# A change to a kernel

A Trainium2 kernel in raw Bass. Each change is traced through the code before it is run; then its result is given, and at the end why.

## The inputs

From the reference program:

~~~python
D_MODEL = 1024
BATCH = 1
SEQ = 256
DEPTH = 2
N_MEM = 256
MIX_HALF = D_MODEL // 2
A_HEADS = 4
A_HEAD_DIM = MIX_HALF // A_HEADS
DILATED_GROUPS = ((128, 1), (512, 4), (2048, 16))
PAD_MULTIPLE = 2048
RG_WIDTH = MIX_HALF
RG_BLOCKS = 4
RG_BLOCK_DIM = RG_WIDTH // RG_BLOCKS
RG_C = 8.0
CONV_WIDTH = 4
POOL_WINDOWS = (2, 4, 8, 16)
POOL_GROUP_DIM = D_MODEL // len(POOL_WINDOWS)
XA_HEADS = 4
XA_HEAD_DIM = D_MODEL // XA_HEADS
D_FF = 4 * D_MODEL
IN_COLS = 3 * MIX_HALF + 2 * RG_WIDTH
N_EVEN = (DEPTH + 1) // 2
N_ODD = DEPTH // 2
EPS = 1e-6
MEM_LEN = 256
HEAD_DIM = 64
N_CONV_GROUPS = 6
CONV_CH = N_CONV_GROUPS * HEAD_DIM
CONV_WIDTH_2 = 31
N_Q_HEADS = 6
N_KV_HEADS = 2
SWA_Q = N_Q_HEADS * HEAD_DIM
SWA_KV = N_KV_HEADS * HEAD_DIM
WINDOW = 128
BLOCK = 128
N_MEM_HEADS = 4
MEM_W = N_MEM_HEADS * HEAD_DIM
D_MIX = CONV_CH + SWA_Q + MEM_W
D_IN = 2 * CONV_CH + SWA_Q + 2 * SWA_KV + MEM_W
D_FF_2 = 2816
ROPE_THETA = 10000.0
_drawn_inputs = setup_inputs
def setup_inputs(seed=0):
    out = dict(first_inputs(seed))
    for name, value in second_inputs(seed + 1).items():
        if name != "x":
            out[name + "_2"] = value
    return out
def setup_inputs(seed=0):
    import zlib
    import numpy as np
    out = dict(_drawn_inputs(seed))
    spreads = {}
    factors = {'mem_norm_g': 8.0,
     'mix_norm_g': 4.711,
     'xattn_norm_g': 8.0,
     'ev_q_norm_g': 8.0,
     'ev_k_norm_g': 8.0,
     'ev_gate_a_b': 8.0,
     'ev_gate_x_b': 8.0,
     'xa_q_norm_g': 8.0,
     'xa_k_norm_g': 8.0,
     'ffn1_norm_2': 5.941,
     'mix_norm_2': 5.474,
     'conv_b_2': 3.491,
     'conv_ln_g_2': 18.051,
     'conv_ln_b_2': 21.975,
     'swa_q_norm_2': 8.0,
     'swa_k_norm_2': 8.0,
     'swa_sinks_2': 32.4,
     'mem_norm_2': 8.0,
     'mem_q_norm_2': 8.0,
     'mem_k_norm_2': 8.0,
     'ffn2_norm_2': 6.538}
    for name, (base, spread) in spreads.items():
        noise = np.random.default_rng([zlib.crc32(name.encode()), seed]).standard_normal(out[name].shape)
        drawn = base * np.exp(spread * noise) if base else spread * noise
        out[name] = __import__('jax').numpy.asarray(drawn.astype(out[name].dtype))
    for name, factor in factors.items():
        out[name] = (out[name] * factor).astype(out[name].dtype)
    return out
~~~

## The kernel

This version passes the check below. Parts that the changes do not touch are left out, as marked.

~~~python
from contextlib import ExitStack
import itertools
import concourse.bass as bass
from concourse import mybir
import numpy as np
F32, F32R, BF16, I32 = mybir.dt.float32, mybir.dt.float32r, mybir.dt.bfloat16, mybir.dt.int32
ACT, ALU, AX = mybir.ActivationFunctionType, mybir.AluOpType, mybir.AxisListType
P = 128
S, D = 256, 1024
NT, KC = S // P, D // P
EPS = 1e-6
UNIT = 2048
# ... lines 13 to 17 left out
HALVES = (slice(0, S), slice(S, 2 * S))
def _columns(widths):
    at, out = 0, {}
    for name, w in widths:
        out[name] = slice(at, at + w)
# ... lines 23 to 33 left out
MS, RX, MM, RM, EM, EMM = (slice(a, a + 2) for a in (0, 2, 4, 6, 8, 10))
MSJ, RJ = slice(12, 14), slice(14, 16)
HEADS = 16
SOFT = 48
POSF = slice(80, 82)
WH = 10
W_NM, W_DEN, W_SINK, W_NSINK, W_VAR = 96, 116, 136, 148, slice(154, 156)
# ... lines 41 to 61 left out
    def at(self, name, *key):
        signal = "vector_step" if name in VECTOR_STEPS else name
        return self.sem(signal), self.known[name, key] if self.known else 1
class Buffers:
    def __init__(self, nc, ctx):
# ... lines 67 to 73 left out
        self.xT = sb("xT", [P, KC, 2, S], F32R)
# ... lines 75 to 77 left out
        self.hT = sb("hT", [P, 32, 2, S], F32R)
# ... lines 79 to 91 left out
        self.ps = ctx.enter_context(nc.psum_tensor("ps", [P, 8, 512], F32))
    def raw(self, u, cs):
        return self.came[:, u % LOW_SLOTS, cs]
    def lo(self, u, cs):
        return self.w_lo[:, u % LOW_SLOTS, cs]
    def hi(self, u, cs):
        return self.w_hi[:, u % SLOTS, cs]
# ... lines 99 to 127 left out
        place, at = ((5, P * j) if j < 8 else (15, 512 + P * (j - 8)) if j < 12 else ((j - 12) // 2, 768 + P * (j % 2)))
# ... lines 129 to 155 left out
        if l is None:
            return self.slot2(10).rearrange("p a (k n) -> p (a k) n", k=4), self.slot2(12).rearrange(
                "p a (k n) -> p (a k) n", k=4)
        return (self.tmp[:, 4 * j:4 * j + 4, :].rearrange("p a (k n) -> p (a k) n", k=2) for j in range(2))
U_XR, U_G, U_QK, U_V, U_WO = 0, 2, 4, 8, 17
U_KEYS, U_VALUES = ((10, 14), (63, 65)), ((12, 13, 16, 25), (67, 68, 69, 74))
U_POOL, U_Q, U_O, U_FF = 62, (21, 70), (26, 75), (30, 79)
U_LAYER, PER_LAYER = 111, 79
L_FFA, L_CONV, L_QK, L_MQ, L_MK, L_MV, L_WO, L_FFB = 0, 33, 36, 38, 40, 41, 42, 46
N_UNITS = U_LAYER + 2 * PER_LAYER
NARROW = frozenset(U_LAYER + PER_LAYER * l + L_MQ + i for l in range(2) for i in range(2))
def prepared(upto):
    return min(upto + (upto >= AHEAD_FROM), N_UNITS - 1)
def width(u):
    return PARTIAL if u in NARROW else UNIT
def chunks_left(f):
    if f in ("xat0", "mlp0", "xat1", "mlp1") or f[:4] == "ffn2":
        return (7,)
    return (7,) if f == "out" else ()
def in_one(f, oc):
    return f == "ffn2_1" and oc == KC - 1
def seen(tag, t):
    return t + 1 if tag == "at0" else NT
def turned_column(tag, mm, t):
    return mm * S + t * P - (P if tag == "at0" and mm else 0)
def even_heads(b):
    qt, kt, vb = b.quad(6), b.quad(4), b.arena[:, 7, :]
    return [dict(q=[qt[:, h, :]], k=[kt[:, h, :]], neg=b.neg_b[:, 0, :], cnt=True,
                 v=lambda mm, cc, h=h: vb[:, mm * 512 + h * P:mm * 512 + h * P + P],
                 place=[(0, P, (h % 2) * S)], bank=2 + h // 2, open=(h % 2 == 0),
                 close=(slice(3 + h, 5 + h), 2) if h % 2 else None) for h in range(4)]
SWA, MEM = range(0, 6), range(6, 10)
class Window:
    def __init__(self, b):
        flat = b.flat2(2)
        self.q = flat[:, 0:768].rearrange("p (k n) -> p k n", k=3)
        self.k = flat[:, 768:1024]
        self.mq = flat[:, 1280:1792].rearrange("p (k n) -> p k n", k=2)
        self.mk = b.arena[:, 15, 0:512].rearrange("p (k n) -> p k n", k=2)
        self.v = b.arena[:, 4, 0:260].rearrange("p (t h c) -> p t h c", t=NT, c=65)
        self.mv = b.arena[:, 4, 260:780].rearrange("p (t h c) -> p t h c", t=NT, c=65)
        self.mk_rows = b.arena[:, 6, 0:512].rearrange("p (t n) -> p t n", t=NT)
        self.mk_junk = b.arena[:, 6, 512:1024].rearrange("p (t n) -> p t n", t=NT)
        self.p = [b.arena[:, a, :].rearrange("p (t s n) -> p t s n", t=NT, s=2) for a in (7, 13)]
        self.pt = [b.arena[:, a, :].rearrange("p (s n) -> p s n", s=2) for a in (8, 14)]
        self.banks = (slice(0, 2), slice(2, 4))
    def scores(self, b, pair, t):
        at, n = t * P * self.tiles(pair, 0), P * self.tiles(pair, t)
        return b.ps[:, 2 * (pair % 2):2 * (pair % 2) + 2, at:at + n]
    def tiles(self, pair, t):
        return t + 1 if pair < 3 else NT
    def column(self, pair, mm, t):
        return P * (2 * mm + t) - (P if pair < 3 and mm else 0)
    def width(self, pair):
        return 3 * P if pair < 3 else 4 * P
def window_rows(b, heads):
    if heads == SWA:
        at, dst = b.ps[:, 6:8, 0:390], b.arena[:, 9, 0:768]
    else:
        at, dst = b.ps[:, 2:4, 0:260], b.arena[:, 10, 512:1024]
    return at.rearrange("p t (h c) -> p t h c", c=65), dst.rearrange("p (t n) -> p t n", t=NT)
def conv_views(b):
    z6 = b.flat2(9)[:, 0:1536].rearrange("p (k n) -> p k n", k=6)
    yp = b.arena[:, 11, 0:3 * 286].rearrange("p (k n) -> p k n", k=3)
    ya, yc, lt = (b.arena[:, a, 0:768].rearrange("p (k n) -> p k n", k=3) for a in (11, 12, 14))
    return z6, yp, ya, yc, lt
HALF_ROWS = (slice(0, 64), slice(64, 128))
SHIFTS, SHARED = 16, 4
VECTOR_TAPS = 2 * (SHIFTS - SHARED)
def pair_rows(b):
    return b.pairs.rearrange("p (k g n) -> p k g n", k=3, g=2)
def shared_sums(b):
    return b.ff[:, 0:2, :]
def by_parity(ap):
    return ap.rearrange("p (n q) -> p q n", q=2)
def tensor_program(nc, b, M):
    pe, ps, at, mark = nc.tensor, b.ps, M.at, M.mark
    ident = b.c("ident")
    def tile(out, u, j, src, k, first, last):
        cs = slice(j * P, j * P + P)
# ... lines 236 to 260 stand in the diff
        out = b.pair(bank)
        for k in range(KC):
            if of is not None:
                pe.wait_ge(*at("xlo", of, k))
            for h in range(2):
                last = tile(out[:, h, :], u, 2 * k + h, b.xT, k, k == 0 and h == 0, k == KC - 1 and h == 1)
        last.then_inc(*mark("unit", u))
    def rows_part(u, out, t, src, ks, pitch, off, first, last_k):
        ts, n = slice(t * P, t * P + P), out.shape[-1]
        for j, k in enumerate(ks):
            cs = slice(off + j * pitch, off + j * pitch + n)
            h, l = src[:, k, 0, ts], src[:, k, 1, ts]
            pe.matmul(out, h, b.hi(u, cs), start=(first and j == 0), stop=False)
            pe.matmul(out, h, b.lo(u, cs), start=False, stop=False)
            last = pe.matmul(out, l, b.hi(u, cs), start=False, stop=(last_k and j == len(ks) - 1))
        return last
    def rows_units(u0, banks, src, halves, n, per_unit, between=None):
        for i, k in enumerate(range(0, KC, per_unit)):
            u, ks = u0 + i, list(range(k, k + per_unit))
            if between:
                between(k)
            pe.wait_ge(*at("lo", u))
            for t in range(NT):
                for h in range(halves):
                    last = rows_part(u, ps[:, banks[t][h], 0:n], t, src, ks, halves * n, h * n, k == 0, k + per_unit == KC)
                if t == 0 and k + per_unit == KC:
                    last.then_inc(*mark("tile0", u))
            last.then_inc(*mark("unit", u))
    def value_unit(u, bank):
        pe.wait_ge(*at("lo", u))
        for t in range(NT):
            last = rows_part(u, ps[:, bank, HALVES[t]], t, b.memT, list(range(KC)), S, 0, t == 0, t == 1)
        last.then_inc(*mark("unit", u))
    def out_projection(u0, f, order, wait_chunk, before=None, first_banks=range(4)):
        for i, ks in enumerate(order):
            u = u0 + i
            pe.wait_ge(*at("lo", u))
            if i < 3:
                for j, k in enumerate(ks):
                    wait_chunk(k)
                    for bk in first_banks if i + j == 0 else range(4):
                        out = b.pair(4 + bk)
                        if before:
                            before(k, bk)
                        for h in range(2):
                            last = tile(out[:, h, :], u, 8 * j + 2 * bk + h, b.xT, k, i + j + h == 0, False)
            else:
                for k in ks:
                    wait_chunk(k)
                for bk in range(4):
                    out = b.pair(4 + bk)
                    for h in range(2):
                        for j, k in enumerate(ks):
                            last = tile(out[:, h, :], u, 8 * j + 2 * bk + h, b.xT, k, False, j == 1 and h == 1)
                    if bk < 3:
                        last.then_inc(*mark("xo", f, bk))
            last.then_inc(*mark("unit", u))
    def column_sums(name, src, bank, at_col=0):
        for t in range(NT):
            last = pe.matmul(ps[:, bank, at_col + t:at_col + t + 1], src[:, t * P:t * P + P], b.c("ones")[:, 0:1],
                             start=True, stop=True)
        last.then_inc(*mark("csum", name))
    def stream_sums(f, bank):
        rest = chunks_left(f)
        pe.wait_ge(*(at("sqsum_x0") if f == "x0" else at("sqsum", f, KC - 1 - len(rest))))
        if rest:
            pe.wait_ge(*at("sq", f, KC - 1))
        srcs = [b.acc()] + [b.sq(c) for c in rest]
        for t in range(NT):
            for n, src in enumerate(srcs):
                last = pe.matmul(ps[:, bank, t:t + 1], src[:, t * P:t * P + P], b.c("ones")[:, 0:1], start=(n == 0),
                                 stop=(n == len(srcs) - 1))
        last.then_inc(*mark("csum", f))
    def memory_sums(tag, bank):
        pe.wait_ge(*at("sqsum_m", tag))
        column_sums(tag, b.acc_m(), bank)
    def spread(f, bank):
        pe.wait_ge(*at("diag", f))
        n = 2 if f == "ffn1_1" else 1
        pe.matmul(ps[:, bank, 0:n * S], b.c("ones"), b.ff[:, 2:2 + n, :].rearrange("p a n -> p (a n)"), start=True,
                  stop=True).then_inc(*mark("spread", f))
    def chunk_transposes(bank, rows, n):
        for j in range(n):
            last = pe.transpose(ps[:, bank, j * P:j * P + P], rows[:, j * P:(j + 1) * P], ident)
        return last
    def key_columns(l, pair, banks, order=(0, 1), between=None):
        tag = f"xk{l}{pair}"
        for t in order:
            pe.wait_ge(*at("hrow", tag, t))
            if between and t == order[1]:
                between()
            chunk_transposes(banks[t], b.k_rows(pair)[:, t, :], 4).then_inc(*mark("ctr", tag, t))
    def scores(tag, i, hd, bank):
        masked = hd.get("neg") is not None
        for t in range(NT):
            n = P * seen(tag, t)
            out = ps[:, bank, t * S:t * S + n]
            if masked:
                pe.matmul(out, b.ident_b[:, :], hd["neg"][:, t * S:t * S + n], start=True, stop=False)
            for j, (q, k) in enumerate(zip(hd["q"], hd["k"])):
                last = pe.matmul(out, q[:, t * P:t * P + P], k[:, 0:n], start=(j == 0 and not masked),
                                 stop=(j == len(hd["q"]) - 1))
        last.then_inc(*mark("sc", tag, i))
    def turned(tag, i, bank):
        pb = b.pb(tag)[:, (i % 2) * 512:(i % 2) * 512 + 512].rearrange("p (t n) -> p t n", t=NT)
        pe.wait_ge(*at("pn", tag, i))
        for t in range(NT):
            for mm in range(seen(tag, t)):
                c = turned_column(tag, mm, t)
                last = pe.transpose(ps[:, bank, c:c + P], pb[:, t, mm * P:mm * P + P], ident)
        last.then_inc(*mark("pt", tag, i))
    def product(tag, i, hd, bank):
        ptb = b.ptb(tag)[:, (i % 2) * 512:(i % 2) * 512 + 512]
        pe.wait_ge(*at("ptc", tag, i))
        for cc, (p0, p1, off) in enumerate(hd["place"]):
            for mm in range(NT):
                t0 = mm if tag == "at0" else 0
                c, n = turned_column(tag, mm, t0), S - t0 * P
                last = pe.matmul(ps[p0:p1, bank, off + t0 * P:off + S], hd["v"](mm, cc), ptb[:, c:c + n],
                                 start=(mm == 0), stop=(mm == NT - 1))
        last.then_inc(*mark("pv", tag, i))
    def feed_forward(f, u, gated, after_first, after_second, in_down=None):
        n = FF2_UPS if gated else FF1_UPS
        if gated:
            for j in range(n):
                for i in range(2):
                    v, bank = u + 2 * j + i, 4 * (j % 2) + 2 * i
                    if j >= 2:
                        pe.wait_ge(*(at("u32", f, j - 2) if i else at("z", f, j - 2)))
                    if j == 1 and i == 1:
                        pe.wait_ge(*at("factor", f))
                    up_unit(v, bank, f if v == u else None)
                    if j == 0:
                        (after_second if i else after_first)()
        else:
            for j in range(n):
                if j >= 2:
                    pe.wait_ge(*at("z", f, j - 2))
                up_unit(u + j, 2 * (j % 2), f if j == 0 else None)
                if j == 0:
                    after_first()
                if j == 1:
                    after_second()
        v = u + (2 * n if gated else n)
        per_out, at_tile = 2 * n, 0
        for oc in range(KC):
# ... lines 407 to 426 stand in the diff
    def nothing():
        pass
    def start_unit(u, bank):
        for k in range(KC):
            if k % 4 == 0:
                pe.wait_ge(*at("lo_half", u, k // 4))
            if u == U_XR:
                pe.wait_ge(*at("xlo", "x0", k))
            for h in range(2):
                last = tile(b.pair(bank)[:, h, :], u, 2 * k + h, b.xT, k, k + h == 0, k == KC - 1 and h == 1)
        last.then_inc(*mark("unit", u))
    def idle_zeros(n):
        zeros = b.arena[:, 15, 0:512].bitcast(BF16)
        pe.wait_ge(*at("idle_zeros"))
        for i in range(n):
            pe.matmul(ps[:, 7, :], zeros[:, 0:P], zeros[:, 0:512], start=True, stop=True)
    idle_zeros(20)
    start_unit(U_XR, 0)
    start_unit(U_XR + 1, 1)
    pe.wait_ge(*at("d_ident"))
    stream_sums("x0", 4)
    head_unit(U_G, 2)
    spread("x0", 4)
    head_unit(U_G + 1, 3)
    pe.wait_ge(*at("factor", "x0"))
    def memory_sums_in_0(k):
        if k == 4:
            pe.wait_ge(*at("scaled", "xr", 0))
            memory_sums("mem1", 0)
    rows_units(U_QK, ((4, 5), (6, 7)), b.xT, 2, 512, 2, memory_sums_in_0)
    pe.wait_ge(*at("ms_m", "mem1"))
    pe.wait_ge(*at("conv", 3))
    pe.wait_ge(*at("d_gates"))
    gw = b.par[:, 0:1024].rearrange("p (g n) -> p g n", g=8)
    def gates(g):
        for ch in range(4):
            last = pe.matmul(ps[:, 2 + ch // 2, HALVES[ch % 2]], gw[:, 4 * g + ch, :], b.quad(2)[:, ch, :], start=True,
                             stop=True)
        last.then_inc(*mark("gmm", g))
    pe.wait_ge(*at("scaled", "gate", 1))
    gates(0)
    rows_units(U_V, ((0,), (1,)), b.xT, 1, 512, 4)
    pe.wait_ge(*at("sig", 0))
    gates(1)
    for name, off, bank in (("k", 512, 6), ("q", 0, 4)):
        for t in range(NT):
            pe.wait_ge(*at("hrow", "qk", t))
            if name == "k" and t == 0:
                pe.wait_ge(*at("hrow", "qk", 1))
            chunk_transposes(bank + t, b.slot2(10)[:, t, off:off + 512], 4).then_inc(*mark("ctr", name, t))
    def keys_pair(l, pair, banks):
        rows_units(U_KEYS[l][pair], ((banks[0],), (banks[1],)), b.memT, 1, 512, 4)
    pe.wait_ge(*at("vcopy", "at0", 1))
    keys_pair(0, 0, (0, 1))
    at0 = even_heads(b)
    pe.wait_ge(*at("mask"))
    pe.wait_ge(*at("col", "q", 1))
    pe.wait_ge(*at("kcol", "k", 1))
    scores("at0", 0, at0[0], 4)
    scores("at0", 1, at0[1], 5)
    value_unit(U_VALUES[0][0], 6)
    turned("at0", 0, 4)
    pe.wait_ge(*at("hrow", "xk00", 1))
    scores("at0", 2, at0[2], 0)
    value_unit(U_VALUES[0][1], 7)
    pe.wait_ge(*at("sig", 1))
    product("at0", 0, at0[0], 2)
    turned("at0", 1, 1)
    scores("at0", 3, at0[3], 5)
    pe.wait_ge(*at("vxcopy", 0, 0))
    pe.wait_ge(*at("vxcopy", 0, 1))
    u = U_KEYS[0][1]
    pe.wait_ge(*at("lo", u))
    for t in range(NT):
        last = rows_part(u, ps[:, 6 + t, :], t, b.memT, [0, 1, 2, 3], 512, 0, True, False)
    last.then_inc(*mark("unit", u))
    product("at0", 1, at0[1], 2)
    turned("at0", 2, 0)
    pe.wait_ge(*at("lo", u + 1))
    for t in range(NT):
        last = rows_part(u + 1, ps[:, 6 + t, :], t, b.memT, [4, 5, 6, 7], 512, 0, False, True)
# ... lines 508 to 528 left out
        tag, heads, bank, uq = f"xa{l}", cross_heads(l), (2, 3, 0, 1), U_Q[l]
# ... lines 530 to 580 left out
    pe.wait_ge(*at("lo", U_POOL))
    for g in range(4):
        for j in range(2):
            pe.wait_ge(*at("xlo", "mix1", 2 * g + j))
        for t in range(NT):
            ts, out = slice(t * P, t * P + P), ps[:, 2 * t + g // 2, HALVES[g % 2]]
            for j in range(2):
                h, l = b.xT[:, 2 * g + j, 0, ts], b.xT[:, 2 * g + j, 1, ts]
                cs = slice((2 * g + j) * S, (2 * g + j) * S + S)
                pe.matmul(out, h, b.hi(U_POOL, cs), start=(j == 0), stop=False)
                pe.matmul(out, h, b.lo(U_POOL, cs), start=False, stop=False)
                last = pe.matmul(out, l, b.hi(U_POOL, cs), start=False, stop=(j == 1))
# ... lines 593 to 598 left out
    for kc in range(KC):
        bank, off, g = kc // 2, (kc % 2) * S, kc // 2
        pe.matmul(ps[:, bank, off:off + S], b.slot2(6)[:, 0, kc * P:kc * P + P], am[:, 0, g, :], start=True, stop=False)
        last = pe.matmul(ps[:, bank, off + P:off + S], b.slot2(6)[:, 1, kc * P:kc * P + P], am[:, 1, g, P:S],
                         start=False, stop=True)
        if kc % 2:
# ... lines 605 to 620 left out
    for l in range(2):
        u0 = U_LAYER + PER_LAYER * l
        fa, mx, fb = f"ffn1_{l}", f"mix_{l}", f"ffn2_{l}"
        W = Window(b)
# ... lines 625 to 640 left out
        rows_units(u0 + L_QK, ((5,), (6,)), b.xT, 1, 512, 4)
        pe.wait_ge(*at("factor", mx))
        rows_units(u0 + L_MQ, ((7,), (4,)), b.xT, 1, 384, 4)
# ... lines 644 to 647 left out
        pe.wait_ge(*at("lo", u0 + L_MK))
# ... lines 649 to 655 left out
        pe.wait_ge(*at("lo", u0 + L_MV))
        pe.wait_ge(*at("hrow", f"qk{l}", 1))
        memory_tile(u0 + L_MV, 0, 6)
        def window_scores(i):
# ... lines 660 to 664 left out
            for t in range(NT):
                out, n, ts = W.scores(b, i, t), P * W.tiles(i, t), slice(t * P, t * P + P)
# ... lines 667 to 691 left out
        def third_channel(n):
            for _ in range(n):
# ... lines 694 to 696 left out
                first, end = s + g == (0 if k == 2 else SHIFTS - SHARED), (s, g) == (SHIFTS - 1, 1)
                if k == 2 and first:
                    pe.wait_ge(*at("second", l))
                    pe.wait_ge(*at("d_taps", l))
                if k == 0 and first:
# ... lines 702 to 706 left out
                i = pe.matmul(ps[:, 4, c:c + P], b.taps_of(k, s, g), yt[:, k, g, s:s + P], start=(first and k != 1),
# ... lines 708 to 774 left out
        def chunk(k):
            if k in (0, 3):
                pe.wait_ge(*at("olo", tag, 2 * k))
            elif k >= 5:
# ... lines 779 to 798 left out
def down_ends(gated):
    per_out = 2 * (FF2_UPS if gated else FF1_UPS)
    ends = {((i + 1) * per_out - 1) // 16: i for i in range(KC)}
    return [ends.get(d) for d in range(per_out // 2)]
def out_ready(M, f, u, gated, i):
    per_out = 2 * (FF2_UPS if gated else FF1_UPS)
    tiles = (i + 1) * per_out
    first = u + (2 * FF2_UPS if gated else FF1_UPS)
    return M.at("oc", f, i) if tiles % 16 else M.at("unit", first + tiles // 16 - 1)
def scalar_program(nc, b, M, d):
    act, ps, at, mark, landed = nc.scalar, b.ps, M.at, M.mark, M.landed
    done_units = [0]
    def highs(upto):
        while done_units[0] <= prepared(upto):
# ... lines 813 to 816 left out
            act.activation(b.hi(u, slice(0, width(u))), b.raw(u, slice(0, width(u))), ACT.Copy).then_inc(*mark("hi", u))
# ... lines 818 to 820 left out
    def x_high(f, c):
        act.activation(b.xT[:, c, 0, :], b.x[:, c, :], ACT.Copy, scale=gain_of(f)[:, c:c + 1]).then_inc(*mark("xhi", f, c))
# ... lines 823 to 855 left out
    def second_half(u, tmp, bank, name, j, free=None):
# ... lines 857 to 873 left out
    def exponentials(tag, i, bank, factors=None, sink=None):
        s = i % 2
        src = ps[:, bank, :].rearrange("p (t n) -> p t n", t=NT)
# ... lines 877 to 881 left out
        for t in range(NT):
            n = P * seen(tag, t)
            e = act.activation(pb[:, t, 0:n], src[:, t, 0:n], ACT.Exp, bias=b.stat[:, at0 + t:at0 + t + 1],
# ... lines 885 to 897 left out
    def head_high(tag, i, ks, bank, free):
# ... lines 899 to 901 left out
        act.activation(b.xT[:, ks, 0, :], ps[:, bank, 0:n * S].rearrange("p (k n) -> p k n", k=n),
# ... lines 903 to 915 left out
    def memory_high(tag, src, c):
        act.activation(b.memT[:, c, 0, :], src[:, c, :], ACT.Copy, scale=b.gain(tag)[:, c:c + 1]).then_inc(*mark("mhi", tag, c))
    def feed_forward(f, u, gated, nxt, spare=None):
        n = FF2_UPS if gated else FF1_UPS
        for j in range(n):
            if gated:
# ... lines 922 to 924 left out
                second_half(v + 1, b.hid(1), bank + 2, f + "u", j, ("u32", f, j - 1) if j else None)
# ... lines 926 to 933 left out
                act.activation(b.hT[:, 2 * j:2 * j + 2, 0, :], b.hid(6), ACT.Copy).then_inc(*mark("hhi", f, j))
            else:
# ... lines 936 to 940 left out
                act.activation(b.hT[:, 2 * j:2 * j + 2, 0, :], b.hid(4 + j % 2), ACT.Copy).then_inc(*mark("hhi", f, j))
        for dn, oc in enumerate(down_ends(gated)):
            v = u + (2 * n if gated else n) + dn
            if oc is not None:
                if not in_one(f, oc):
                    act.wait_ge(*out_ready(M, f, u, gated, oc))
                    if oc:
                        act.wait_ge(*at("osum", f, oc - 1))
                    act.activation(b.ff[:, 0, :], ps[:, 4 + oc % 4, S:2 * S], ACT.Copy).then_inc(*mark("ohalf", f, oc))
                if oc == KC - 1:
                    x_chunk(nxt, oc)
            highs(v + 3)
            if oc is not None and oc < KC - 1:
                x_chunk(nxt, oc)
# ... lines 955 to 961 left out
    for half in range(2):
# ... lines 963 to 965 left out
        cs = slice(1024 * half, 1024 * half + 1024)
        act.wait_ge(*at(f"d_first{half}"))
        act.activation(b.hi(0, cs), b.raw(0, cs), ACT.Copy).then_inc(*mark("hi_half", U_XR, half))
        if half == 0:
            act.dma_start(b.cst[:, :], d["const"]).then_inc(*landed("d_ident"))
    for half in range(2):
        cs = slice(1024 * half, 1024 * half + 1024)
        act.wait_ge(*at(f"d_second{half}"))
        act.activation(b.hi(1, cs), b.raw(1, cs), ACT.Copy).then_inc(*mark("hi_half", U_XR + 1, half))
# ... lines 975 to 1060 left out
    head_high("at0", 1, slice(4, 6), 2, U_V + 1)
# ... lines 1062 to 1066 left out
    act.activation(b.xT[:, 0:4, 0, :], b.quad(8), ACT.Copy).then_inc(*mark("yhi"))
    value_copy(0, 2, 0)
    highs(19)
    head_high("at0", 3, slice(6, 8), 3, U_V + 1)
# ... lines 1071 to 1078 left out
    def cross(l, out):
        tag, uq, uo, bank = f"xa{l}", U_Q[l], U_O[l], (2, 3, 0, 1)
# ... lines 1081 to 1088 left out
        def high(h):
            head_high(tag, h, slice(2 * h, 2 * h + 2), bank[h], uq + 3)
# ... lines 1091 to 1151 left out
    def load_memory(l):
        raw, _ = b.raw_mem(l)
        act.wait_ge(*at("hlo", "mlp1" if l == 0 else "ffn2_0", 15 if l == 0 else 10))
# ... lines 1155 to 1169 left out
    for l in range(2):
        u0 = U_LAYER + PER_LAYER * l
        fa, mx, fb = f"ffn1_{l}", f"mix_{l}", f"ffn2_{l}"
        W = Window(b)
# ... lines 1174 to 1176 left out
        def load_taps(dn):
            if dn == 0:
                act.wait_ge(*at("hlo", fa, FF2_UPS - 1))
                act.dma_start(b.tmp[:, :, :], d["third_taps"][l].rearrange("p (a n) -> p a n", a=8)).then_inc(*landed("d_taps", l))
        feed_forward(fa, u0 + L_FFA, True, mx, load_taps)
        for dst, cs in ((b.arena[:, 5, :], slice(0, 1024)), (b.arena[:, 15, 512:1024], slice(1024, 1536))):
            act.dma_start(dst, d["shared_taps"][l, :, cs]).then_inc(*landed("d_shared", l, cs.start))
# ... lines 1184 to 1205 left out
        for t, bank in enumerate((7, 4)):
# ... lines 1207 to 1215 left out
        for t in range(NT):
            ts = slice(t * P, t * P + P)
# ... lines 1218 to 1221 left out
        def soft(i):
# ... lines 1223 to 1225 left out
            for t in range(NT):
                src, n = W.scores(b, i, t), P * W.tiles(i, t)
                for side in range(2):
                    at0 = W_NM + WH * t + 2 * i + side
                    e = act.activation(W.p[i % 2][:, t, side, 0:n], src[:, side, :], ACT.Exp, bias=b.stat[:, at0:at0 + 1])
# ... lines 1231 to 1282 left out
        act.activation(b.xT[:, 0:2, 0, :], b.pair(6), ACT.Copy)
        act.activation(b.xT[:, 2, 0, :], ps[:, 7, 0:S], ACT.Copy).then_inc(*mark("ohi", tag, SWA.start))
# ... lines 1285 to 1292 left out
        act.activation(b.xT[:, 3:5, 0, :], b.pair(0), ACT.Copy).then_inc(*mark("ohi", tag, MEM.start))
# ... lines 1294 to 1300 left out
        def conv_high(k):
            act.wait_ge(*at("conv_gate", l, k))
            act.activation(b.xT[:, 5 + k, 0, :], ya[:, k, :], ACT.Copy).then_inc(*mark("ychi", l, k))
# ... lines 1304 to 1314 left out
    for p in range(2):
        act.wait_ge(*at("done", 2 * p + 1))
        act.dma_start(d["out"][:, 2 * (2 * p + 1):2 * (2 * p + 1) + 2, :],
                      b.tmp[:, 4 + 2 * p + 1, :].rearrange("p (k n) -> p k n", k=2)).then_inc(*landed("d_out_b", p))
def vector_program(nc, b, M, d):
    dve, ps, at, mark = nc.vector, b.ps, M.at, M.mark
    done_units = [1]
    def lows(upto):
        while done_units[0] <= prepared(upto):
            u = done_units[0]
            done_units[0] += 1
            cs = slice(0, width(u))
            dve.wait_ge(*at("hi", u))
            dve.tensor_tensor(b.lo(u, cs), b.raw(u, cs), b.hi(u, cs).bitcast(F32), ALU.subtract).then_inc(*mark("lo", u))
    def gain_of(f):
        return b.g1("g_joined") if f == "ffn1_1" else b.gain(f)
    def x_low(f, c):
        dve.wait_ge(*at("xhi", f, c))
        dve.scalar_tensor_tensor(b.xT[:, c, 1, :], b.x[:, c, :], gain_of(f)[:, c:c + 1], b.xT[:, c, 0, :].bitcast(F32),
# ... lines 1334 to 1372 left out
    def halves_sum(dst, tmp, bank, label, name, j):
        dve.wait_ge(*at("half", name, j))
        dve.tensor_tensor(dst, ps[:, bank:bank + 2, 0:S], tmp, ALU.add).then_inc(*mark(label, *(
            (name, j) if label != "u32" else (name[:-1], j))))
# ... lines 1377 to 1382 left out
    def memory_low(tag, src, c):
        dve.wait_ge(*at("mhi", tag, c))
        dve.scalar_tensor_tensor(b.memT[:, c, 1, :], src[:, c, :], b.gain(tag)[:, c:c + 1], b.memT[:, c, 0, :].bitcast(F32),
                                 ALU.mult, ALU.subtract).then_inc(*mark("mlo", tag, c))
    def chunk_sum(tag, sq, dst, done):
# ... lines 1388 to 1391 left out
        dve.tensor_tensor(dst, sq[:, 0, :], sq[:, 1, :], ALU.add).then_inc(*done)
# ... lines 1393 to 1420 left out
    def largest(tag, i, bank, sink=None):
        nm = b.stat[:, SOFT + 8 * (i % 2):SOFT + 8 * (i % 2) + 2]
        src = ps[:, bank, :].rearrange("p (t n) -> p t n", t=NT)
        dve.wait_ge(*at("sc", tag, i))
        if seen(tag, 0) < NT:
            for t in range(NT):
                m = dve.tensor_reduce(nm[:, t:t + 1], src[:, t, 0:P * seen(tag, t)], AX.X, ALU.max, negate=sink is None)
        else:
            m = dve.tensor_reduce(nm, src, AX.X, ALU.max, negate=sink is None)
# ... lines 1430 to 1457 left out
    def head_low(tag, i, ks, bank):
        n = ks.stop - ks.start
        dve.wait_ge(*at("ohi", tag, i))
        dve.tensor_tensor(b.xT[:, ks, 1, :], ps[:, bank, 0:n * S].rearrange("p (k n) -> p k n", k=n),
                          b.xT[:, ks, 0, :].bitcast(F32), ALU.subtract).then_inc(*mark("olo", tag, i))
    def feed_forward(f, u, gated, nxt, spare=None, in_up=None):
        n = FF2_UPS if gated else FF1_UPS
        for j in range(n):
            if gated:
                v, bank = u + 2 * j, 4 * (j % 2)
                z, sg, gs, u32, h32 = (b.hid(i) for i in (2, 3, 4, 5, 6))
# ... lines 1469 to 1480 left out
                halves_sum(u32, b.hid(1), bank + 2, "u32", f + "u", j)
# ... lines 1482 to 1489 left out
                dve.tensor_tensor(h32, gs, u32, ALU.mult).then_inc(*mark("h32", f, j))
# ... lines 1491 to 1503 left out
            dve.tensor_tensor(b.hT[:, 2 * j:2 * j + 2, 1, :], h32, b.hT[:, 2 * j:2 * j + 2, 0, :].bitcast(F32),
                              ALU.subtract).then_inc(*mark("hlo", f, j))
# ... lines 1506 to 1508 left out
        for dn, oc in enumerate(down_ends(gated)):
            v = u + (2 * n if gated else n) + dn
            if oc is not None:
                if in_one(f, oc):
                    dve.wait_ge(*out_ready(M, f, u, gated, oc))
                    dve.wait_ge(*at("xadd", nxt, oc - 1))
                    dve.tensor_tensor(s, ps[:, 4 + oc % 4, 0:S], b.factor(), ALU.mult).then_inc(*mark("oscaled", f, oc))
                else:
                    dve.wait_ge(*at("ohalf", f, oc))
                    dve.tensor_tensor(s, ps[:, 4 + oc % 4, 0:S], b.ff[:, 0, :], ALU.add).then_inc(*mark("osum", f, oc))
                    dve.wait_ge(*at("osum", f, oc))
                    dve.tensor_tensor(s, s, b.factor(), ALU.mult).then_inc(*mark("oscaled", f, oc))
                dve.wait_ge(*at("oscaled", f, oc))
                xs = b.x[:, oc, :]
                dve.scalar_tensor_tensor(xs, s, 0.5 if gated else 1.0, xs, ALU.mult, ALU.add).then_inc(*mark("xadd", nxt, oc))
                if oc == KC - 1 and nxt != "out":
                    x_low(nxt, oc)
            lows(v + 3)
            if oc is not None and oc < KC - 1 and nxt != "out":
                x_low(nxt, oc)
# ... lines 1529 to 1531 left out
    for half in range(2):
        for c in range(4 * half, 4 * half + 4):
            x_low("x0", c)
        cs = slice(1024 * half, 1024 * half + 1024)
        dve.wait_ge(*at("hi_half", U_XR, half))
        dve.tensor_tensor(b.lo(0, cs), b.raw(0, cs), b.hi(0, cs).bitcast(F32),
                          ALU.subtract).then_inc(*mark("lo_half", U_XR, half))
    for half in range(2):
        cs = slice(1024 * half, 1024 * half + 1024)
        dve.wait_ge(*at("hi_half", U_XR + 1, half))
        dve.tensor_tensor(b.lo(1, cs), b.raw(1, cs), b.hi(1, cs).bitcast(F32),
# ... lines 1543 to 1633 left out
    head_low("at0", 1, slice(4, 6), 2)
# ... lines 1635 to 1644 left out
    dve.tensor_tensor(b.xT[:, 0:4, 1, :], b.quad(8), b.xT[:, 0:4, 0, :].bitcast(F32), ALU.subtract).then_inc(*mark("ylo"))
    lows(19)
    head_low("at0", 3, slice(6, 8), 3)
# ... lines 1648 to 1650 left out
    def cross(l, f, out):
        tag, uq, uo, bank = f"xa{l}", U_Q[l], U_O[l], (2, 3, 0, 1)
# ... lines 1653 to 1671 left out
        def low(h):
            head_low(tag, h, slice(2 * h, 2 * h + 2), bank[h])
# ... lines 1674 to 1735 left out
    for kc in range(KC):
        dve.wait_ge(*at("pooled", kc // 2))
        xs = b.x[:, kc, :]
        dve.scalar_tensor_tensor(xs, ps[:, kc // 2, HALVES[kc % 2]], b.g1("od")[:, kc:kc + 1], xs, ALU.mult,
                                 ALU.add).then_inc(*mark("xadd", "xat1", kc))
        if kc >= 3 and kc % 2:
            x_low("xat1", kc - 3)
            x_low("xat1", kc - 2)
# ... lines 1744 to 1763 left out
    for l in range(2):
        u0 = U_LAYER + PER_LAYER * l
        fa, mx, fb = f"ffn1_{l}", f"mix_{l}", f"ffn2_{l}"
        W = Window(b)
# ... lines 1768 to 1860 left out
        def normalized_rows(group):
            den, n = b.by_head(W_DEN, group), len(group)
            src, dst = window_rows(b, group)
            sums = src[:, :, :, 64]
# ... lines 1865 to 1871 left out
            for t in range(NT):
                o = dve.tensor_tensor(dst[:, t, :].rearrange("p (h c) -> p h c", h=n), src[:, t, :, 0:64],
                                      den[:, t, :].unsqueeze(2).broadcast_to([P, n, 64]), ALU.mult)
            o.then_inc(*mark("orow", l, group.start))
        def row_lows(group):
            dve.wait_ge(*at("ohi", tag, group.start))
            parts = ((slice(3, 5), b.pair(0)),) if group == MEM else ((slice(0, 2), b.pair(6)), (slice(2, 3), ps[:, 7:8, 0:S]))
            for ks, src in parts:
                o = dve.tensor_tensor(b.xT[:, ks, 1, :], src, b.xT[:, ks, 0, :].bitcast(F32), ALU.subtract)
# ... lines 1881 to 1924 left out
        def conv_low(k):
            dve.wait_ge(*at("ychi", l, k))
            dve.tensor_tensor(b.xT[:, 5 + k, 1, :], ya[:, k, :], b.xT[:, 5 + k, 0, :].bitcast(F32),
# ... lines 1928 to 1941 left out
    for p in range(4):
        dve.wait_ge(*at("xg", 2 * p + 1))
        dve.tensor_tensor(b.hid(4 + p), b.hid(p), ps[:, 0, 0:S].unsqueeze(1).broadcast_to([P, 2, S]),
                          ALU.mult).then_inc(*mark("done", p))
def gpsimd_program(nc, b, M):
    pool, at, mark = nc.gpsimd, M.at, M.mark
    def power(dst, src, n, done):
        pool.tensor_tensor(dst, src, b.mhalf[:, 0:n], ALU.pow).then_inc(*done)
# ... lines 1950 to 1977 left out
    def joined_sums():
        f = "ffn1_1"
        for c in range(KC):
            for name, acc, src, done in (("sq", b.acc(), b.ff[:, 2 + c % 2, :], mark("sqsum", f, c)),
                                         ("sq_j", b.acc_j(), b.ff[:, 4 + c % 2, :], mark("sqsum_j", c))):
                pool.wait_ge(*(at("sq", f, c) if name == "sq" else at("sq_j", c)))
                if c:
                    pool.wait_ge(*(at("sqsum", f, c - 1) if name == "sq" else at("sqsum_j", c - 1)))
                    pool.tensor_tensor(acc, acc, src, ALU.add).then_inc(*done)
                else:
                    pool.tensor_copy(acc, src).then_inc(*done)
# ... lines 1989 to 2031 left out
    for l in range(2):
# ... lines 2033 to 2047 left out
        W = Window(b)
# ... lines 2049 to 2060 left out
def sync_program(nc, b, M, d):
    sp, at, landed = nc.sync, M.at, M.landed
    for half in range(2):
        cs = slice(1024 * half, 1024 * half + 1024)
        sp.dma_start(b.x[:, 4 * half:4 * half + 4, :], d["x_in"][:, 4 * half:4 * half + 4, :]).then_inc(*landed(f"d_x{half}"))
        sp.dma_start(b.raw(0, cs), d["weights"][0, :, cs]).then_inc(*landed(f"d_first{half}"))
    for half in range(2):
        cs = slice(1024 * half, 1024 * half + 1024)
        sp.dma_start(b.raw(1, cs), d["weights"][1, :, cs]).then_inc(*landed(f"d_second{half}"))
    for u in range(2, N_UNITS):
        cs = slice(0, width(u))
        if u >= LOW_SLOTS:
            sp.wait_ge(*at("unit", u - LOW_SLOTS))
        sp.dma_start(b.raw(u, cs), d["weights"][u, :, cs]).then_inc(*landed("d_w%d" % (u % LOW_SLOTS), u))
    for p in range(2):
        sp.wait_ge(*at("done", 2 * p))
# ... lines 2077 to 2160 left out
    half = np.arange(64)
# ... lines 2162 to 2218 left out
~~~

## The check

Each version is built for the chip and then run in the instruction-level simulator with its race detector on. The run must end, and the outputs must be finite and agree with the reference within bounds. A version can fail by a data race, a semaphore race, a deadlock, NaN or inf, wrong values, a read of memory that it has not written, or a refusal by the build. The simulator fills memory that was never written with NaN and refuses most reads of bytes that still belong to an earlier tile.

## Change 1, to the kernel above

~~~diff
--- before.py
+++ after.py
@@ -236,25 +236,26 @@
         pe.matmul(out, b.hi(u, cs), src[:, k, 0, :], start=first, stop=False)
         pe.matmul(out, b.lo(u, cs), src[:, k, 0, :], start=False, stop=False)
         return pe.matmul(out, b.hi(u, cs), src[:, k, 1, :], start=False, stop=last)
-    def wide_tile(bank, u, j, src, k, first, last):
-        cs = slice(j * P, j * P + P)
-        hi, lo = b.hi(u, cs), b.lo(u, cs)
-        if first:
-            pe.matmul(ps[:, bank, :].rearrange("p (a n) -> p a n", a=2), hi, src[:, k, :, :], start=True, stop=False)
-            return pe.matmul(ps[:, bank, 0:S], lo, src[:, k, 0, :], start=False, stop=last)
-        pe.matmul(ps[:, bank, 0:S], lo, src[:, k, 0, :], start=False, stop=False)
-        return pe.matmul(ps[:, bank, :].rearrange("p (a n) -> p a n", a=2), hi, src[:, k, :, :], start=False, stop=last)
+    def high_part(bank, u, j, src, k, first):
+        pe.matmul(ps[:, bank, :].rearrange("p (a n) -> p a n", a=2), b.hi(u, slice(j * P, j * P + P)), src[:, k, :, :],
+                  start=first, stop=False)
+    def low_part(bank, u, j, src, k, last):
+        return pe.matmul(ps[:, bank, 0:S], b.lo(u, slice(j * P, j * P + P)), src[:, k, 0, :], start=False, stop=last)
     def up_unit(u, bank, of=None):
-        pe.wait_ge(*at("lo", u))
+        pe.wait_ge(*at("hi", u))
         if of is None:
             for h in range(2):
                 for k in range(KC):
-                    last = wide_tile(bank + h, u, 2 * k + h, b.xT, k, k == 0, k == KC - 1)
+                    high_part(bank + h, u, 2 * k + h, b.xT, k, k == 0)
         else:
             for k in range(KC):
                 pe.wait_ge(*at("xlo", of, k))
                 for h in range(2):
-                    last = wide_tile(bank + h, u, 2 * k + h, b.xT, k, k == 0, k == KC - 1)
+                    high_part(bank + h, u, 2 * k + h, b.xT, k, k == 0)
+        pe.wait_ge(*at("lo", u))
+        for h in range(2):
+            for k in range(KC):
+                last = low_part(bank + h, u, 2 * k + h, b.xT, k, k == KC - 1)
         last.then_inc(*mark("unit", u))
     def head_unit(u, bank, of=None):
         pe.wait_ge(*at("lo", u))
@@ -407,20 +408,28 @@
             bank = 4 + oc % 4
             if oc >= 4:
                 pe.wait_ge(*at("osum", f, oc - 4))
-            for kc in range(per_out):
-                if at_tile % 16 == 0:
+            done = 0
+            while done < per_out:
+                run = range(done, min(per_out, done + 16 - at_tile % 16))
+                pe.wait_ge(*at("hi", v))
+                if in_one(f, oc):
                     pe.wait_ge(*at("lo", v))
-                if oc == 0 and kc % 2 == 0:
-                    pe.wait_ge(*at("hlo", f, kc // 2))
-                if in_one(f, oc):
-                    last = tile(ps[:, bank, 0:S], v, at_tile % 16, b.hT, kc, kc == 0, kc == per_out - 1)
+                    for kc in run:
+                        last = tile(ps[:, bank, 0:S], v, (at_tile + kc - done) % 16, b.hT, kc, kc == 0, kc == per_out - 1)
                 else:
-                    last = wide_tile(bank, v, at_tile % 16, b.hT, kc, kc == 0, kc == per_out - 1)
-                at_tile += 1
+                    for kc in run:
+                        if oc == 0 and kc % 2 == 0:
+                            pe.wait_ge(*at("hlo", f, kc // 2))
+                        high_part(bank, v, (at_tile + kc - done) % 16, b.hT, kc, kc == 0)
+                    pe.wait_ge(*at("lo", v))
+                    for kc in run:
+                        last = low_part(bank, v, (at_tile + kc - done) % 16, b.hT, kc, kc == per_out - 1)
+                at_tile += len(run)
+                done += len(run)
                 if at_tile % 16 == 0:
                     last.then_inc(*mark("unit", v))
                     v += 1
-                elif kc == per_out - 1:
+                elif done == per_out:
                     last.then_inc(*mark("oc", f, oc))
             if in_down and oc == 5:
                 in_down()
~~~

### Trace

1. Hunk by hunk.
- `wide_tile` is replaced by `high_part` (hi weights against both source halves, 512 columns) and `low_part` (lo weights, columns 0:256).
- `up_unit` waits on `hi` of u, issues 16 high parts into `bank` and `bank+1`, waits on `lo` of u, issues 16 low parts, then marks `unit`.
- The down loop of `feed_forward` is cut into runs that end at a unit edge or at the end of the oc. Each waits `hi`, issues high parts into bank `4 + oc % 4`, waits `lo`, then issues low parts. `in_one` keeps `tile`, after both waits.
- The `oc` mark now tests `done == per_out`.

2. Index arithmetic, gated case. The down end count `(i + 1) * per_out` and D_FF_2 = 2816 over 256 columns per up unit give FF2_UPS = 11 and per_out = 22.
- oc 0: at_tile 0, run 0..15, tiles 0..15, unit mark. Then at_tile 16, done 16, run 16..21, `(16 + kc - 16) % 16` = 0..5, at_tile 22, `oc` mark.
- oc 3: at_tile 66, 66 % 16 = 2, run 0..13 gives tiles 2..15, then at_tile 80 and run 14..21 gives tiles 0..7.
- oc 7: at_tile 154, residue 10, run 0..5 gives 10..15, then at_tile 160, kc 6..21 gives 0..15. At 176 the unit is marked and `oc` is not.
The old loop produces the same marks, and `out_ready` makes the same distinction. With D_FF = 4096, per_out is 32 and every oc is two whole units. No index fault.

3. Does the PSUM arithmetic survive? For one bank, the k = 0 high part has start=True over 512 columns; this clears and sets the bank's bits. High parts 1..7 add to all 512. All eight low parts have start=False and add to columns 0:256. The two h values use separate banks, so neither clears the other. A second run inside one oc has `kc == 0` false, so it does not clear. The same three products per k are summed in another order; fp32 rounding alone changes.

4. Columns 256:512 never see stop=True now. Is that a fault? The Trainium skill's page on PSUM says `last_mm` has no observable effect on hardware. The unchanged `product` for at0 also has stop=True only on its mm = 1 matmul, which writes only the last 128 of the head's 256 columns, then the whole range is read. The suspicion has no support.

5. Are the weights present? `hi(u)` is written by `act.activation(b.hi(u, ...)).then_inc(*mark("hi", u))`, and `lo(u)` by Vector after `dve.wait_ge(*at("hi", u))`. Each new read follows its own wait. Vector reading hi(u) beside the PE is a read beside a read.

6. Slot reuse. The DMA into `raw(u)` waits on `unit` of `u - LOW_SLOTS`; `unit` still follows a PE wait on `lo`, so raw has been consumed and the lo slot has been read. The final low matmul carries the mark, and the tensor-engine page states that matmuls complete in program order, so earlier high parts are covered. Reuse of the hi slot stands in omitted lines, but its release point, `unit`, keeps its meaning.

7. Could the new wait order deadlock? For oc 0 the PE takes hlo 0..7 before lo of the first down unit. The old code needed the same signals before the unit mark. The old first wait was lo, which moves nothing forward by itself. No new cycle appears.

8. What else did the removed leading wait on `lo` order? Lo is a Vector signal, so it also ordered the PE after every earlier Vector instruction covered by it. Hi is a Scalar signal. Every first start=True write into a bank by `high_part` now relies on other waits for Vector's PSUM reads.

9. First up unit: each high part follows `xlo` of f, k. By k = 7 the PE has followed Vector's last x chunk, which comes after `xadd` and the reads of banks 4..7. Later j wait for z or u32 of j-2: j = 2 rewrites banks 0,1 after z(0), banks 2,3 after u32(0). The bank pair at j = 1, i = 1 has the `factor` wait. These places have named guards.

10. Down, oc >= 4: `osum` of oc-4 covers Vector's read and, through `ohalf`, Scalar's. The ungated form uses banks 0..3 for ups, so its down banks do not meet a recent up result. What of the gated form?

11. Gated tail: `bank = 4 * (j % 2) + 2 * i`. At j = 9 unit u+18 fills banks 4,5 and u+19 fills 6,7. At j = 10 the PE waits only for z(8) and u32(8), then fills 0..3. Down oc 0 writes bank 4. Its waits at kc = 0 are now `hi(u+22)` and `hlo(f, 0)`. The needed event is z(9), where Vector's `halves_sum` reads `ps[:, bank:bank+2, 0:S]` with bank = 4. hlo(f, 0) is nine iterations too early. hlo(f, 9) is awaited only at kc = 18, after bank 4 has been overwritten from kc = 0. The old code first waited on `lo(u+22)`, which Vector can issue after z(9).

12. Does hi(u+22) itself carry z(9)? Scalar's j loop reads the second half of each bank, and its later activations must use Vector results. The placement of `highs` in the gated up loop is in omitted lines. The down loop uses `highs(v + 3)` with `prepared` adding one; that distance at v = u+18 reaches exactly u+22. If the call follows the copy of bank 4's second half, nothing makes Scalar wait for Vector's z(9) first. The PE's own lo(u+20) and lo(u+21) waits at j = 10 would belong to an earlier Vector iteration at that distance. If it follows the sigmoid's input wait, z(9) is covered. Printed lines do not close this.

13. Banks 5, 6 and 7 for oc 1..3 come after all hlo waits of oc 0, including hlo(f, 10), so they are closed. Only bank 4 is exposed: a PE write with start=True beside a Vector read of the same bank, which the PSUM page calls a collision and which loses z's data.

14. Weighing. Indices, accumulation bits, marks and slots hold. The surviving fault candidate is the lost ordering between z(9) on bank 4 and the first down high part. It depends on the unseen place of `highs`, but no printed wait supplies the order. The forecast is a data race on PSUM, with material doubt.

Verdict before the run: it fails with a data race (chance of passing: 45 in 100).

### Result

The version failed with a data race.

~~~text
PsumBankConflict: PSUM bank conflict (core 0): PE WRITE(ps) and the earlier DVE READ(ps) both use PSUM bank 4, partitions 0-31, and nothing orders them: the earlier instruction is DVE instruction #656 and engine PE is only synchronized with DVE instructions through #654.
Prior Instruction I-4353 : DVE TensorTensor wait:S[half]>=51 out=[dt.float32@tmp_set+1024:[[4096, 128], [1, 512]]] in=[dt.float32@ps_set+2048:[[4096, 128], [512, 2], [1, 256]], dt.float32@tmp_set:[[4096, 128], [1, 512]]] op=AluOpType.add  update:S[z]++1
Current Instruction I-11831 :  PE Matmult wait:S[hlo]>=33 out=[dt.float32@ps_set+2048:[[4096, 128], [1, 512]]] in=[dt.float32r@hT_set:[[16384, 128], [1, 512]], dt.float32r@w_hi_set+2048:[[8192, 128], [1, 128]]] start_tensor_calc=True stop_tensor_calc=False tile_size=(128, 128) tile_position=(0, 0) 
~~~

## Trying a fix

Step 11 found it. Bank 4's start=True matmul, waiting `hlo` >= 33, is only ordered after DVE #654; `halves_sum` #656, waiting `half` >= 51, still reads banks 4 and 5 and marks `z`. The gated down loop must wait z(n-2), which is z(9), before oc 0.

~~~diff
--- before.py
+++ after.py
@@ -410,4 +410,6 @@
                 pe.wait_ge(*at("osum", f, oc - 4))
             done = 0
+            if gated and oc == 0:
+                pe.wait_ge(*at("z", f, n - 2))
             while done < per_out:
                 run = range(done, min(per_out, done + 16 - at_tile % 16))
~~~

z(9) is marked by the Vector read itself, and that read follows Scalar's half of the same banks, so bank 4 is free. It needs no down result, so no cycle arises. Banks 5 to 7 follow hlo(f, 10), and ungated ups stay in banks 0 to 3. The remaining risk is another ordering once given by `lo`, such as an early up unit whose bank has a reader in left-out lines. Chance of passing: 85 in 100.

The patched version passed the check.

The patched version passed, so `z` of `n - 2` supplies the order the message asked for; it was not run on a chip. The patch cures the fault. Only the first down matmul of each gated block waits more, and the split into high and low parts stays. The run tests all gated blocks together, and no early up unit met the risk that the forecast left open.

## Why change 1 failed

The rule comes from the message and from the PSUM page of the Trainium skill: two engines on one bank and quadrant must be ordered. Before the change `pe.wait_ge(*at("lo", v))`, a Vector signal, stood ahead of the first write into bank 4. The place of that `lo` after z(9) in Vector's program is in left-out lines; it is inferred from the kernel that passed. On a chip an overlap raises PSUM_COLLISION and gives wrong reads, and an early write destroys z's input; how often the timing allows it was not measured.

The trace in hindsight. Step 11 decided it, with `hlo(f, 0)` as the only printed Vector wait left at kc = 0. The result settles the doubt of step 12, that `hi(u+22)` might carry z(9): it does not. Step 11 has one false phrase: at j = 10 the PE "waits only for z(8) and u32(8)". `up_unit` also waits `hi` and `lo` of u+20 and u+21, as step 12 partly says, and those did not reach the Vector read either. Step 12 rested on omitted lines for the place of `highs`. Step 6 left hi slot reuse to omitted lines. The recounted 22, 154, 160 and 176 hold. The patched version showed no second fault.

To carry over. When a leading wait moves from one engine's signal to another's, list what the old wait also ordered, and find for each first write into a reused PSUM bank the remaining order that covers the other engines' earlier accesses to it, above all where one loop hands its banks to the next.
